# A change to a kernel

A Trainium2 kernel in Tile. Each change is traced through the code before it is run; then its result is given, and at the end why.

## The inputs

From the reference program:

~~~python
D_MODEL = 1024
BATCH = 1
SEQ = 512
DEPTH = 2
HEAD_DIM = 64
A_Q_HEADS = 8
A_KV_HEADS = 2
A_GROUP = A_Q_HEADS // A_KV_HEADS
WINDOW = 128
BLOCK = 128
ROPE_THETA = 500000.0
ROPE_DIM = HEAD_DIM // 4
A_WIDTH = A_Q_HEADS * HEAD_DIM
KV_WIDTH = A_KV_HEADS * HEAD_DIM
B_GROUPS = 8
B_GROUP_DIM = 64
B_WIDTH = B_GROUPS * B_GROUP_DIM
CHUNK = 128
EVEN_IN_WIDTH = A_WIDTH + 2 * KV_WIDTH + 2 * B_WIDTH
EVEN_MIX_WIDTH = A_WIDTH + B_WIDTH
POOL_WINDOWS = (2, 4, 8, 16)
POOL_GROUPS = len(POOL_WINDOWS)
POOL_WIDTH = D_MODEL
POOL_GROUP_DIM = POOL_WIDTH // POOL_GROUPS
MEM_LEN = 256
X_HEADS = 4
X_HEAD_DIM = D_MODEL // X_HEADS
N_EXPERTS = 16
N_EXPERT_GROUPS = 4
EXPERTS_PER_GROUP = N_EXPERTS // N_EXPERT_GROUPS
TOP_K = 2
D_EXPERT = D_MODEL // 2
ALPHA = (2.0 * DEPTH) ** 0.25
BETA = (8.0 * DEPTH) ** -0.25
LN_EPS = 1e-5
kernel_name = "hybrid_swa_sgu_pool_memxattn_groupmoe"
~~~

The reference program's inputs, by name, type and shape:

~~~text
x: float32 [1, 512, 1024]
mem: float32 [1, 256, 1024]
positions: int32 [1, 512]
router_w: float32 [1024, 16]
router_bias: float32 [16]
l0_w_in: float32 [1024, 1792]
l0_sinks: float32 [8]
l0_sgu_ln_g: float32 [512]
l0_sgu_ln_b: float32 [512]
l0_sgu_w: float32 [8, 128, 128]
l0_sgu_b: float32 [8, 128]
l0_w_out: float32 [1024, 1024]
l0_ln1_g: float32 [1024]
l0_ln1_b: float32 [1024]
l0_xq: float32 [1024, 1024]
l0_xkv: float32 [1024, 2048]
l0_xo: float32 [1024, 1024]
l0_ln2_g: float32 [1024]
l0_ln2_b: float32 [1024]
l0_e_gate: float32 [16, 1024, 512]
l0_e_up: float32 [16, 1024, 512]
l0_e_down: float32 [16, 512, 1024]
l0_ln3_g: float32 [1024]
l0_ln3_b: float32 [1024]
l1_w_in: float32 [1024, 1024]
l1_pool_w: float32 [4, 256, 256]
l1_pool_scale: float32 [1024]
l1_w_out: float32 [1024, 1024]
l1_ln1_g: float32 [1024]
l1_ln1_b: float32 [1024]
l1_xq: float32 [1024, 1024]
l1_xkv: float32 [1024, 2048]
l1_xo: float32 [1024, 1024]
l1_ln2_g: float32 [1024]
l1_ln2_b: float32 [1024]
l1_e_gate: float32 [16, 1024, 512]
l1_e_up: float32 [16, 1024, 512]
l1_e_down: float32 [16, 512, 1024]
l1_ln3_g: float32 [1024]
l1_ln3_b: float32 [1024]
~~~

## The kernel

This version passes the check below.

~~~python
import math
from contextlib import ExitStack
import concourse.bass as bass
import concourse.tile as tile
from concourse import mybir
from concourse._compat import with_exitstack
from concourse.bass import ds
from concourse.masks import make_identity
F32 = mybir.dt.float32
F32R = mybir.dt.float32r
BF = mybir.dt.bfloat16
I32 = mybir.dt.int32
AF = mybir.ActivationFunctionType
ALU = mybir.AluOpType
AX = mybir.AxisListType
PSUM = bass.MemoryType.PSUM
DRAM = bass.MemoryType.DRAM
D = 1024
KC = D // 128
SEQ = 512
NT = SEQ // 128
MEM = 256
NE = 16
DE = 512
ALPHA = 4.0 ** 0.25
EPS = 1e-5
NEG = -1.0e30
LOW = -3.0e38
SKIP = 8192
UNITS = 42
MM_BANKS = 4
MOE_DEPTH = 14
INV_FREQ = [1.0, 0.1939227432012558, 0.03760603070259094, 0.007292664609849453,
            0.0014142135623842478, 0.00027424818236552154, 5.3182957344688475e-05,
            1.0313385246263351e-05]
def two_pi_parts():
    parts, rest = [], 2.0 * math.pi
    for _ in range(3):
        m, e = math.frexp(rest)
        p = math.ldexp(math.floor(m * 256.0), e - 8)
        parts.append(p)
        rest -= p
    return parts + [rest]
def dram_rows(ap, n):
    return bass.AP(tensor=ap.tensor, offset=ap.offset, ap=[[0, 128], [1, n]])
@with_exitstack
def kernel_body(ctx: ExitStack, tc: tile.TileContext, I, out, stop=None):
    nc = tc.nc
    pool = lambda name, bufs, **kw: ctx.enter_context(tc.tile_pool(name=name, bufs=bufs, **kw))
    consts = pool("consts", 1)
    units = pool("units", UNITS)
    small = pool("small", 2)
    mmp = pool("mm", MM_BANKS, space=PSUM)
    tpp = pool("tp", 8 - MM_BANKS, space=PSUM)
    dram = pool("scratch", 1, space=DRAM)
    act = nc.scalar.activation
    vec = nc.vector
    mm = nc.tensor.matmul
    transpose = nc.tensor.transpose
    def unit(shape, dt=F32, name="u"):
        return units.tile(shape, dt, name=name, tag="u")
    def mmt(name="mm"):
        return mmp.tile([128, 512], F32, name=name, tag="mm")
    def tpt(name="tp"):
        return tpp.tile([128, 4, 128], F32, name=name, tag="tp")
    def sm(shape, dt=F32, name="sm", bufs=None):
        bufs = bufs or (1 if name[:2] in ("r_", "r4", "r1", "o_") else 2)
        return small.tile(shape, dt, name=name, tag=name, bufs=bufs)
    def tok(t):
        return slice(t * 128, (t + 1) * 128)
    class Stream:
        def __init__(self):
            self.specs, self.span, self.raw = [], {}, {}
            self.loaded = self.taken = 0
            self.depth = 8
        def plan(self, key, w):
            k, n = w.shape
            a = 1024 // n
            first = len(self.specs)
            for i in range(0, k // 128, a):
                self.specs.append((w[i * 128:(i + a) * 128].rearrange("(j p) n -> p j n", p=128), a, n))
            self.span[key] = (first, len(self.specs))
        def pump(self, upto):
            while self.loaded < min(upto, len(self.specs)):
                ap, a, n = self.specs[self.loaded]
                raw = unit([128, a, n], name="raw")
                nc.sync.dma_start(raw, ap)
                self.raw[self.loaded] = raw
                self.loaded += 1
        def take(self, key):
            first, end = self.span[key]
            assert first == self.taken, key
            parts = []
            for i in range(first, end):
                self.pump(i + 1 + self.depth)
                raw = self.raw.pop(i)
                _, a, n = self.specs[i]
                hi = unit([128, a, n], F32R, name="whi")
                act(hi, raw, AF.Copy)
                lo = unit([128, a, n], F32R, name="wlo")
                vec.tensor_sub(lo, raw, hi.bitcast(F32))
                parts += [(hi[:, j], lo[:, j]) for j in range(a)]
            self.taken = end
            return parts
    W = Stream()
    halves = lambda key, w, c0=0: [W.plan((key, n), w[:, c0 + n * 512:c0 + (n + 1) * 512]) for n in range(2)]
    def plan():
        w_in = I["l0_w_in"]
        W.plan("q", w_in[:, 0:512])
        W.plan("kv", w_in[:, 512:768])
        W.plan("bv", w_in[:, 1280:1792])
        W.plan("bu", w_in[:, 768:1280])
        halves("l0_k", I["l0_xkv"])
        for p in ("l0_", "l1_"):
            if p == "l1_":
                halves("l1_v", I["l1_xkv"], D)
                W.plan(("w_in", 1), I["l1_w_in"][:, 512:])
                W.plan(("w_in", 0), I["l1_w_in"][:, :512])
                W.plan("pool_w", I["l1_pool_w"].rearrange("g c d -> (g c) d"))
            halves(p + "w_out", I[p + "w_out"])
            if p == "l0_":
                W.plan(("l0_v", 0), I["l0_xkv"][:, D:D + 512])
            halves(p + "xq", I[p + "xq"])
            if p == "l0_":
                W.plan(("l0_v", 1), I["l0_xkv"][:, D + 512:])
            halves(p + "xo", I[p + "xo"])
            if p == "l0_":
                halves("l1_k", I["l1_xkv"])
            wg, wu, wd = I[p + "e_gate"], I[p + "e_up"], I[p + "e_down"]
            W.plan((p, "g", 0), wg[0])
            W.plan((p, "u", 0), wu[0])
            for e in range(NE):
                if e + 1 < NE:
                    W.plan((p, "g", e + 1), wg[e + 1])
                W.plan((p, "d", e), wd[e])
                if e + 1 < NE:
                    W.plan((p, "u", e + 1), wu[e + 1])
    plan()
    ident = consts.tile([128, 128], F32, name="ident")
    make_identity(nc, ident)
    X = []
    for t in range(NT):
        x = consts.tile([128, D], F32, name=f"x{t}")
        nc.sync.dma_start(x, I["x"][0, tok(t)])
        X.append(x)
    W.pump(4)
    half_neg = consts.tile([128, 16], F32, name="half_neg")
    vec.memset(half_neg, -0.5)
    class Split:
        def __init__(self, n=SEQ, name="xT"):
            self.per = 1024 // n
            self.h = [unit([128, self.per, n], F32R, name + "h") for _ in range(KC // self.per)]
            self.l = [unit([128, self.per, n], F32R, name + "l") for _ in range(KC // self.per)]
        def hi(self, k, s=slice(None)):
            return self.h[k // self.per][:, k % self.per, s]
        def lo(self, k, s=slice(None)):
            return self.l[k // self.per][:, k % self.per, s]
    def split_to(hi, lo, src):
        act(hi, src, AF.Copy)
        vec.tensor_sub(lo, src, hi.bitcast(F32))
    def transpose_split(rows, dst, t, chunks=range(KC)):
        s = tok(t)
        step = min(dst.per, 4)
        for c0 in chunks[::4]:
            tp = tpt()
            for j in range(4):
                transpose(tp[:, j], rows(c0 + j), ident)
            for j in range(0, 4, step):
                i, o = (c0 + j) // dst.per, (c0 + j) % dst.per
                split_to(dst.h[i][:, o:o + step, s], dst.l[i][:, o:o + step, s], tp[:, j:j + step])
    def x_rows(t):
        return lambda c: X[t][:, c * 128:(c + 1) * 128]
    def mm3(ps, sh, sl, mh, ml, first, last):
        mm(ps, sh, mh, start=first, stop=False)
        mm(ps, sh, ml, start=False, stop=False)
        mm(ps, sl, mh, start=False, stop=last)
    def rows_together(xT, w, n, evac):
        acc = [mmt() for _ in range(NT)]
        for k in range(KC):
            h, l = w[k]
            for t in range(NT):
                mm3(acc[t][:, :n], xT.hi(k, tok(t)), xT.lo(k, tok(t)), h, l, k == 0, k == KC - 1)
        for t in range(NT):
            evac(t, acc[t][:, :n])
    def rows_of_tile(xT, w, n, t):
        ps = mmt()[:, :n]
        for k in range(KC):
            h, l = w[k]
            mm3(ps, xT.hi(k, tok(t)), xT.lo(k, tok(t)), h, l, k == 0, k == KC - 1)
        return ps
    def cols(xT, w, evac, order=range(KC)):
        acc = [mmt() for _ in range(4)]
        for i, k in enumerate(order):
            h, l = w[k]
            for m in range(4):
                s = tok(m)
                mm3(acc[m], h[:, s], l[:, s], xT.hi(k), xT.lo(k), i == 0, i == KC - 1)
        for m in range(4):
            evac(m, acc[m])
    class Norm:
        def __init__(self, g, b):
            self.g = unit([128, D], name="ln_g")
            nc.gpsimd.dma_start(self.g, dram_rows(g, D))
            self.b = unit([128, D], name="ln_b")
            nc.gpsimd.dma_start(self.b, dram_rows(b, D))
            self.st = {}
        def stats(self, t, n):
            if t not in self.st:
                self.st[t] = sm([128, 2, 6], name="ln_st", bufs=5)
            vec.bn_stats(self.st[t][:, n], X[t][:, n * 512:(n + 1) * 512])
        def residual(self, t, n, ps):
            xs = X[t][:, n * 512:(n + 1) * 512]
            vec.scalar_tensor_tensor(xs, xs, ALPHA, ps, op0=ALU.mult, op1=ALU.add)
            self.stats(t, n)
        def norm(self, t):
            x = X[t]
            mv = sm([128, 2], name="ln_mv", bufs=4)
            vec.bn_aggr(mv, self.st[t])
            rs = sm([128, 2], name="ln_rs", bufs=4)
            vec.tensor_scalar_add(rs[:, 0:1], mv[:, 1:2], EPS)
            nc.gpsimd.tensor_tensor(rs[:, 1:2], rs[:, 0:1], half_neg[:, 0:1], op=ALU.pow)
            vec.scalar_tensor_tensor(x, x, mv[:, 0:1], self.g, op0=ALU.subtract, op1=ALU.mult)
            vec.scalar_tensor_tensor(x, x, rs[:, 1:2], self.b, op0=ALU.mult, op1=ALU.add)
    def project_and_norm(xT, key, ln, then):
        rows_together(xT, W.take((key, 0)), 512, lambda t, ps: ln.residual(t, 0, ps))
        w = W.take((key, 1))
        for t in range(NT):
            ln.residual(t, 1, rows_of_tile(xT, w, 512, t))
            ln.norm(t)
            then(t)
    def mem_split():
        mT = Split(MEM, "memT")
        for t in range(2):
            rows = unit([128, D], name="mem")
            nc.gpsimd.dma_start(rows, I["mem"][0, tok(t)])
            transpose_split(lambda c: rows[:, c * 128:(c + 1) * 128], mT, t)
        return mT
    def mem_keys(key, mT, kT):
        for n in range(2):
            w = W.take((key, n))
            for m in range(4):
                ps = mmt()[:, :MEM]
                s = tok(m)
                for k in range(KC):
                    h, l = w[k]
                    mm3(ps, h[:, s], l[:, s], mT.hi(k), mT.lo(k), k == 0, k == KC - 1)
                act(kT[n][:, m], ps, AF.Copy)
                yield
    def mem_values(key, mT, v):
        for n in range(2):
            w = W.take((key, n))
            for t in range(2):
                act(v[t][:, n * 512:(n + 1) * 512], rows_of_tile(mT, w, 512, t), AF.Copy)
                yield
    def steps(gen, n):
        for _ in range(n):
            next(gen, None)
    def rope_tables():
        pos_i = sm([128, NT], I32, name="pos_i", bufs=1)
        nc.gpsimd.dma_start(pos_i, I["positions"][0].rearrange("(t p) -> p t", p=128))
        pos = sm([128, NT], name="pos", bufs=1)
        vec.tensor_copy(pos, pos_i)
        inv = sm([128, 8], name="inv", bufs=1)
        for j, f in enumerate(INV_FREQ):
            nc.gpsimd.memset(inv[:, j:j + 1], f)
        ang = sm([128, NT, 8], name="ang", bufs=1)
        vec.tensor_tensor(ang, pos[:, :, None].to_broadcast([128, NT, 8]),
                          inv[:, None, :].to_broadcast([128, NT, 8]), op=ALU.mult)
        magic = 12582912.0
        cs = []
        for name, quarter in (("cos", 0.25), ("sin", 0.0)):
            n = sm([128, NT, 8], name="turns")
            vec.tensor_scalar(n, ang, 1.0 / (2.0 * math.pi), quarter, op0=ALU.mult, op1=ALU.add)
            vec.tensor_scalar_add(n, n, magic)
            vec.tensor_scalar_add(n, n, -magic)
            r = sm([128, NT, 8], name="angle")
            src = ang
            for p in two_pi_parts():
                vec.scalar_tensor_tensor(r, n, -p, src, op0=ALU.mult, op1=ALU.add)
                src = r
            if quarter:
                vec.tensor_scalar_add(r, r, math.pi / 2.0)
            vec.tensor_scalar(r, r, 3.1415925, -3.1415925, op0=ALU.min, op1=ALU.max)
            o = consts.tile([128, NT, 2, 8], F32, name=name)
            for i in range(2):
                act(o[:, :, i], r, AF.Sin)
            cs.append(o)
        return cs
    def even_mixer(xT):
        qr = [unit([128, 2, 512], name="q") for _ in range(2)]
        kv = unit([128, NT, 256], name="kv")
        rows_together(xT, W.take("q"), 512, lambda t, ps: act(qr[t // 2][:, t % 2], ps, AF.Copy))
        cos, sin = rope_tables()
        w = W.take("kv")
        for t in range(NT):
            act(kv[:, t], rows_of_tile(xT, w, 256, t), AF.Copy)
        sk8 = consts.tile([128, 8], F32, name="sinks8")
        nc.gpsimd.dma_start(sk8, dram_rows(I["l0_sinks"], 8))
        sk = consts.tile([128, 2, 4], F32, name="sinks")
        vec.tensor_copy(sk.rearrange("p g (a c) -> p g a c", a=2), sk8.rearrange("p (g c a) -> p g a c", g=2, c=2))
        mask = consts.tile([128, 256], F32, name="band")
        nc.gpsimd.memset(mask, 0.0)
        nc.gpsimd.affine_select(mask[:, :128], mask[:, :128], pattern=[[1, 128]], base=0, channel_multiplier=-1,
                                compare_op=ALU.is_gt, fill=NEG)
        nc.gpsimd.affine_select(mask[:, 128:], mask[:, 128:], pattern=[[-1, 128]], base=0, channel_multiplier=1,
                                compare_op=ALU.is_ge, fill=NEG)
        qT = [unit([128, 2, SEQ], name="qT") for _ in range(2)]
        kT = unit([128, 2, SEQ], name="kTd")
        bv = [unit([128, 2, 512], name="bv") for _ in range(2)]
        bu = [unit([128, 2, 512], name="bu") for _ in range(2)]
        mixA = [unit([128, 2, 512], name="mixA") for _ in range(2)]
        def rotate(t):
            hq = qr[t // 2][:, t % 2].rearrange("p (h d) -> p h d", d=64)
            hk = kv[:, t, 0:128].rearrange("p (h d) -> p h d", d=64)
            rc, rs = (sm([128, 10, 16], name="rope_" + i, bufs=1) for i in "cs")
            for h, a, b in ((hq, 0, 8), (hk, 8, 10)):
                bc = lambda x: x[:, t].rearrange("p a b -> p (a b)")[:, None, :].to_broadcast([128, b - a, 16])
                vec.tensor_tensor(rc[:, a:b], h[:, :, 0:16], bc(cos), op=ALU.mult)
                vec.tensor_tensor(rs[:, a:b], h[:, :, 0:16], bc(sin), op=ALU.mult)
                vec.tensor_tensor(h[:, :, 0:8], rc[:, a:b, 0:8], rs[:, a:b, 8:16], op=ALU.subtract)
                vec.tensor_tensor(h[:, :, 8:16], rc[:, a:b, 8:16], rs[:, a:b, 0:8], op=ALU.add)
            kd = sm([128, 2, 2, 64], name="kd")
            for i in range(2):
                vec.tensor_copy(kd[:, :, i], hk)
            tp = tpt()
            for c in range(4):
                transpose(tp[:, c], qr[t // 2][:, t % 2, c * 128:(c + 1) * 128], ident)
            for g in range(2):
                act(qT[g][:, :, tok(t)], tp[:, 2 * g:2 * g + 2], AF.Copy)
            tp = tpt()
            for g in range(2):
                transpose(tp[:, g], kd[:, g].rearrange("p a b -> p (a b)"), ident)
            act(kT[:, :, tok(t)], tp[:, 0:2], AF.Copy)
        def scores(b, g):
            s = tok(b)
            nk = 256 if b else 128
            ks = slice((b + 1) * 128 - nk, (b + 1) * 128)
            S = unit([128, 4, 256], name="S")
            for a in range(2):
                p3 = mmt().rearrange("p (c k) -> p c k", c=2)
                pr = slice(a * 64, (a + 1) * 64)
                for c in range(2):
                    mm(p3[:, c, :nk], qT[g][pr, c, s], kT[pr, g, ks], start=True, stop=True)
                vec.scalar_tensor_tensor(
                    S[:, 2 * a:2 * a + 2, :nk], p3[:, :, :nk], 0.125,
                    mask[:, None, 256 - nk:].to_broadcast([128, 2, nk]), op0=ALU.mult, op1=ALU.add)
            m = sm([128, 4], name="at_m")
            vec.tensor_reduce(m, S[:, :, :nk], axis=AX.X, op=ALU.max)
            vec.tensor_tensor(m, m, sk[:, g], op=ALU.max)
            nm = sm([128, 2, 4], name="at_nm")
            vec.tensor_scalar_mul(nm[:, 0], m, -1.0)
            vec.tensor_tensor(nm[:, 1], sk[:, g], m, op=ALU.subtract)
            den = sm([128, 3, 4], name="at_den")
            act(den[:, 1], nm[:, 1], AF.Exp)
            for i in range(4):
                act(S[:, i, :nk], S[:, i, :nk], AF.Exp, bias=nm[:, 0, i:i + 1], accum_out=den[:, 0, i:i + 1])
            vec.tensor_tensor(den[:, 2], den[:, 0], den[:, 1], op=ALU.add)
            vec.reciprocal(den[:, 2], den[:, 2])
            return b, g, S, den
        def values(b, g, S, den):
            blocks = [b - 1, b] if b else [b]
            nb = len(blocks)
            PT = unit([128, 4, 2, 128], name="PT")
            for h2 in range(2):
                tp = tpt()
                for i in range(2):
                    for kb in range(nb):
                        transpose(tp[:, 2 * i + kb], S[:, 2 * h2 + i, kb * 128:(kb + 1) * 128], ident)
                src = tp.rearrange("p (i k) q -> p i k q", i=2)[:, :, :nb]
                if h2:
                    vec.tensor_copy(PT[:, 2 * h2:2 * h2 + 2, :nb], src)
                else:
                    act(PT[:, 2 * h2:2 * h2 + 2, :nb], src, AF.Copy)
            pv = tpt("pv").rearrange("p a b -> p (a b)")
            for i in range(4):
                for j, kb in enumerate(blocks):
                    mm(pv[:, i * 64:(i + 1) * 64], PT[:, i, j], kv[:, kb, 128 + g * 64:192 + g * 64],
                       start=j == 0, stop=j == nb - 1)
            vec.tensor_tensor(
                mixA[b // 2][:, b % 2, g * 256:(g + 1) * 256].rearrange("p (c a d) -> p a c d", a=2, c=2),
                pv[:, 0:256].rearrange("p (a c d) -> p a c d", a=2, c=2),
                den[:, 2].rearrange("p (a c) -> p a c", a=2)[:, :, :, None].to_broadcast([128, 2, 2, 64]),
                op=ALU.mult)
        def dense():
            for key, dst in (("bv", bv), ("bu", bu)):
                w = W.take(key)
                for t in range(NT):
                    act(dst[t // 2][:, t % 2], rows_of_tile(xT, w, 512, t), AF.Gelu_apprx_tanh)
                    yield
        fill = dense()
        pend = None
        rotate(0)
        for b in range(NT):
            if b + 1 < NT:
                rotate(b + 1)
            for g in range(2):
                s = scores(b, g)
                steps(fill, 1)
                if pend:
                    values(*pend)
                pend = s
        gbt = unit([128, 2, 512], name="sgu_gb")
        nc.gpsimd.dma_start(gbt[:, 0], dram_rows(I["l0_sgu_ln_g"], 512))
        nc.gpsimd.dma_start(gbt[:, 1], dram_rows(I["l0_sgu_ln_b"], 512))
        bs = consts.tile([128, 8], F32, name="sgu_b")
        nc.gpsimd.dma_start(bs, I["l0_sgu_b"].rearrange("g t -> t g"))
        ws = unit([128, 8, 128], name="sgu_w")
        nc.gpsimd.dma_start(ws, I["l0_sgu_w"].rearrange("g t s -> t g s"))
        nc.gpsimd.affine_select(ws, ws, pattern=[[0, 8], [-1, 128]], base=0, channel_multiplier=1,
                                compare_op=ALU.is_ge, fill=0.0)
        values(*pend)
        wsT = unit([128, 8, 128], name="sgu_wT")
        for q in range(2):
            tp = tpt()
            for j in range(4):
                transpose(tp[:, j], ws[:, 4 * q + j], ident)
            act(wsT[:, 4 * q:4 * q + 4], tp, AF.Copy)
        memT = mem_split()
        mem_kT = [unit([128, 4, MEM], name="mkT") for _ in range(2)]
        fill = mem_keys("l0_k", memT, mem_kT)
        mT = Split(name="mixT")
        def gate(t):
            v2, u2 = bv[t // 2][:, t % 2], bu[t // 2][:, t % 2]
            v3 = v2.rearrange("p (g c) -> p g c", g=8)
            st = sm([128, 8, 6], name="sgu_st")
            mv = sm([128, 8, 2], name="sgu_mv")
            for g in range(8):
                vec.bn_stats(st[:, g], v3[:, g])
                vec.bn_aggr(mv[:, g], st[:, g])
            rs = sm([128, 2, 8], name="sgu_rs")
            vec.tensor_scalar_add(rs[:, 0], mv[:, :, 1], EPS)
            nc.gpsimd.tensor_tensor(rs[:, 1], rs[:, 0], half_neg[:, :8], op=ALU.pow)
            bc = lambda a: a[:, :, None].to_broadcast([128, 8, 64])
            vec.tensor_tensor(v3, v3, bc(mv[:, :, 0]), op=ALU.subtract)
            vec.tensor_tensor(v3, v3, bc(rs[:, 1]), op=ALU.mult)
            vec.tensor_tensor(v2, v2, gbt[:, 0], op=ALU.mult)
            vec.tensor_tensor(v2, v2, gbt[:, 1], op=ALU.add)
            ps = mmt()
            for g in range(8):
                mm(ps[:, g * 64:(g + 1) * 64], wsT[:, g], v3[:, g], start=True, stop=True)
            vec.tensor_tensor(v3, ps.rearrange("p (g c) -> p g c", g=8), bc(bs), op=ALU.add)
            vec.tensor_tensor(u2, u2, v2, op=ALU.mult)
        for t in range(NT):
            gate(t)
            transpose_split(lambda c: mixA[t // 2][:, t % 2, c * 128:(c + 1) * 128], mT, t, range(4))
            steps(fill, 2)
            transpose_split(lambda c: bu[t // 2][:, t % 2, (c - 4) * 128:(c - 3) * 128], mT, t, range(4, 8))
        steps(fill, 9)
        return mT, memT, mem_kT
    def odd_mixer(xT):
        inv = consts.tile([128, 16], F32, name="inv_count")
        for j in range(16):
            nc.gpsimd.memset(inv[:, j:j + 1], 1.0 / (j + 1))
        psc = consts.tile([128, KC], F32, name="pool_scale")
        nc.gpsimd.dma_start(psc, I["l1_pool_scale"].rearrange("(c p) -> p c", p=128))
        pT = Split(name="poolT")
        def pooled(g, h):
            win = 2 << g
            src, sh = h, 1
            while sh < win:
                d = unit([128, 2, SEQ], name="sums")
                vec.tensor_copy(d[:, :, :sh], src[:, :, :sh])
                vec.tensor_tensor(d[:, :, sh:], src[:, :, sh:], src[:, :, :SEQ - sh], op=ALU.add)
                src, sh = d, 2 * sh
            edge = src[:, :, :win - 1]
            vec.tensor_tensor(edge, edge, inv[:, None, :win - 1].to_broadcast([128, 2, win - 1]), op=ALU.mult)
            vec.tensor_tensor(edge, edge, h[:, :, :win - 1], op=ALU.subtract)
            rest = src[:, :, win - 1:]
            vec.scalar_tensor_tensor(rest, rest, 1.0 / win, h[:, :, win - 1:], op0=ALU.mult, op1=ALU.subtract)
            split_to(pT.h[g], pT.l[g], src)
        hT = {g: unit([128, 2, SEQ], name="hT") for g in (2, 3, 0, 1)}
        for n in (1, 0):
            cols(xT, W.take(("w_in", n)),
                 lambda m, ps: act(hT[2 * n + m // 2][:, m % 2], ps, AF.Copy))
            for g in (2 * n + 1, 2 * n):
                pooled(g, hT[g])
        w = W.take("pool_w")
        mT = Split(name="mapT")
        for g in (3, 2, 1, 0):
            for m in range(2):
                ps = mmt()
                for k in range(2):
                    h, l = w[2 * g + k]
                    mm3(ps, h[:, tok(m)], l[:, tok(m)], pT.hi(2 * g + k), pT.lo(2 * g + k), k == 0, k == 1)
                c = 2 * g + m
                act(mT.hi(c), ps, AF.Copy, scale=psc[:, c:c + 1])
                vec.scalar_tensor_tensor(mT.lo(c), ps, psc[:, c:c + 1], mT.hi(c).bitcast(F32),
                                         op0=ALU.mult, op1=ALU.subtract)
        return mT
    def cross_attention(xT, key, kT, v, fill):
        qT = [unit([128, 2, SEQ], name="xqT") for _ in range(4)]
        for n in range(2):
            cols(xT, W.take((key, n)), lambda m, ps: act(qT[2 * n + m // 2][:, m % 2], ps, AF.Copy))
        PT = [unit([128, 2, SEQ], name="xPT") for _ in range(4)]
        def scores(t):
            S = unit([128, 4, MEM], name="xS")
            m = sm([128, 4], name="x_m")
            nm = sm([128, 4], name="x_nm")
            den = sm([128, 2, 4], name="x_den")
            for hp in range(2):
                ps = mmt().rearrange("p (h k) -> p h k", h=2)
                for i in range(2):
                    h = 2 * hp + i
                    for j in range(2):
                        c = 2 * h + j
                        mm(ps[:, i], qT[h][:, j, tok(t)], kT[c // 4][:, c % 4], start=j == 0, stop=j == 1)
                hs = slice(2 * hp, 2 * hp + 2)
                vec.tensor_reduce(m[:, hs], ps, axis=AX.X, op=ALU.max)
                vec.tensor_scalar_mul(nm[:, hs], m[:, hs], -0.0625)
                for i in range(2):
                    h = 2 * hp + i
                    act(S[:, h], ps[:, i], AF.Exp, bias=nm[:, h:h + 1], scale=0.0625, accum_out=den[:, 0, h:h + 1])
                vec.reciprocal(den[:, 1, hs], den[:, 0, hs])
                for i in range(2):
                    h = 2 * hp + i
                    vec.tensor_scalar_mul(S[:, h], S[:, h], den[:, 1, h:h + 1])
            return S
        def turn(t, S):
            for hp in range(2):
                tp = tpt()
                for i in range(2):
                    for k in range(2):
                        transpose(tp[:, 2 * i + k], S[:, 2 * hp + i, k * 128:(k + 1) * 128], ident)
                for i in range(2):
                    (vec.tensor_copy if i else nc.scalar.copy)(PT[2 * hp + i][:, :, tok(t)], tp[:, 2 * i:2 * i + 2])
        prev = None
        for t in range(NT):
            S = scores(t)
            if prev is not None:
                turn(t - 1, prev)
            prev = S
        turn(NT - 1, prev)
        steps(fill, 9)
        oT = Split(name="oT")
        for h in range(4):
            for j in range(2):
                c = 2 * h + j
                ps = mmt()
                for k in range(2):
                    mm(ps, v[k][:, c * 128:(c + 1) * 128], PT[h][:, k], start=k == 0, stop=k == 1)
                split_to(oT.hi(c), oT.lo(c), ps)
        return oT
    class Tables:
        def __init__(self):
            self.w = consts.tile([128, KC, NE], F32, name="router_w")
            nc.gpsimd.dma_start(self.w, I["router_w"].rearrange("(k p) e -> p k e", p=128))
            self.b = consts.tile([128, NE], F32, name="router_b")
            nc.gpsimd.dma_start(self.b, dram_rows(I["router_bias"], NE))
            small_ints = dict(allow_small_or_imprecise_dtypes=True)
            self.slot = consts.tile([128, 128], F32, name="slot")
            nc.gpsimd.iota(self.slot, pattern=[[1, 128]], base=1, channel_multiplier=0, **small_ints)
            self.desc = consts.tile([128, NE], F32, name="desc")
            nc.gpsimd.iota(self.desc, pattern=[[-1, NE]], base=NE, channel_multiplier=0, **small_ints)
            self.ones = consts.tile([128, 128], BF, name="ones_b")
            nc.gpsimd.memset(self.ones, 1.0)
            self.upto = consts.tile([128, 128], BF, name="upto")
            nc.gpsimd.affine_select(self.upto, self.ones, pattern=[[1, 128]], base=0, channel_multiplier=-1,
                                    compare_op=ALU.is_ge, fill=0.0)
            self.tok = consts.tile([128, NT, NE, 5], BF, name="tokv")
            f = consts.tile([128, 2, NT], F32, name="tokf")
            nc.gpsimd.iota(f[:, 0], pattern=[[0, NT]], base=0, channel_multiplier=1, **small_ints)
            nc.gpsimd.iota(f[:, 1], pattern=[[128, NT]], base=-SKIP, channel_multiplier=0, **small_ints)
            for i in range(2):
                vec.tensor_copy(self.tok[:, :, :, i], f[:, i, :, None].to_broadcast([128, NT, NE]))
            self.xg = []
            for i in range(2):
                xg = consts.tile([128, D], F32, name=f"xg{i}")
                nc.gpsimd.memset(xg, 0.0)
                self.xg.append(xg)
    class Router:
        def __init__(self, p, tb):
            self.p, self.tb = p, tb
            self.x_dram = dram.tile([SEQ, D], F32, name=p + "x")
            self.y_dram = dram.tile([SEQ, D], F32, name=p + "y")
            self.lg = sm([128, NT, NE], name="r_lg")
            self.idx = sm([128, NE], I32, name="r_idx")
            self.ws = sm([128, NE], name="r_ws")
        def tile_in(self, t):
            nc.scalar.dma_start(self.x_dram[tok(t)], X[t])
            xa = unit([128, D], name="xa")
            act(xa, X[t], AF.Copy, scale=ALPHA)
            nc.scalar.dma_start(self.y_dram[tok(t)], xa)
            xT = unit([128, KC, 128], name="rxT")
            for q in range(2):
                tp = tpt()
                for j in range(4):
                    transpose(tp[:, j], X[t][:, (4 * q + j) * 128:(4 * q + j + 1) * 128], ident)
                act(xT[:, 4 * q:4 * q + 4], tp, AF.Copy)
            ps = tpt("lg")[:, 0, :NE]
            for k in range(KC):
                mm(ps, xT[:, k], self.tb.w[:, k], start=k == 0, stop=k == KC - 1)
            vec.tensor_copy(self.lg[:, t], ps)
        def route(self):
            tb = self.tb
            T3 = [128, NT, NE]
            lg = self.lg
            b4 = lambda a: a[:, :, None].to_broadcast(T3)
            tt, red = vec.tensor_tensor, vec.tensor_reduce
            w4 = lambda n: sm([128, NT], name="r4_" + n)
            w16 = lambda n: sm(T3, name="r16_" + n)
            mx = w4("mx")
            red(mx, lg, axis=AX.X, op=ALU.max)
            tt(lg, lg, b4(mx), op=ALU.subtract)
            sc = w16("sc")
            act(sc, lg, AF.Exp)
            total = w4("sum")
            red(total, sc, axis=AX.X, op=ALU.add)
            vec.reciprocal(total, total)
            tt(sc, sc, b4(total), op=ALU.mult)
            bi = w16("bi")
            tt(bi, sc, tb.b[:, None, :].to_broadcast(T3), op=ALU.add)
            bi4 = bi.rearrange("p t (g e) -> p t g e", e=4)
            v = [bi4[:, :, :, i] for i in range(4)]
            q = sm([128, 8, NT, 4], name="r_q")
            tt(q[:, 0], v[0], v[1], op=ALU.max)
            tt(q[:, 1], v[0], v[1], op=ALU.min)
            tt(q[:, 2], v[2], v[3], op=ALU.max)
            tt(q[:, 3], v[2], v[3], op=ALU.min)
            tt(q[:, 4], q[:, 0], q[:, 2], op=ALU.max)
            tt(q[:, 5], q[:, 0], q[:, 2], op=ALU.min)
            tt(q[:, 6], q[:, 1], q[:, 3], op=ALU.max)
            tt(q[:, 5], q[:, 5], q[:, 6], op=ALU.max)
            gs = q[:, 7]
            tt(gs, q[:, 4], q[:, 5], op=ALU.add)
            def first_max(dst, src, n, tag):
                m = w4("m" + tag)
                bc = lambda a: a[:, :, None].to_broadcast([128, NT, n])
                red(m, src, axis=AX.X, op=ALU.max)
                tt(dst, src, bc(m), op=ALU.is_equal)
                tt(dst, dst, tb.desc[:, None, :n].to_broadcast([128, NT, n]), op=ALU.mult)
                red(m, dst, axis=AX.X, op=ALU.max)
                tt(dst, dst, bc(m), op=ALU.is_equal)
            gsel = sm([128, NT, 4], name="r_gsel")
            first_max(gsel, gs, 4, "g")
            rest = sm([128, NT, 4], name="r_rest")
            vec.tensor_scalar(rest, gsel, -LOW, LOW, op0=ALU.mult, op1=ALU.add)
            mb = w16("mb")
            mb4 = mb.rearrange("p t (g e) -> p t g e", e=4)
            b44 = lambda a: a[:, :, :, None].to_broadcast([128, NT, 4, 4])
            tt(mb4, bi4, b44(gsel), op=ALU.mult)
            tt(mb4, mb4, b44(rest), op=ALU.add)
            s1, mk = w16("s1"), w16("mk")
            first_max(s1, mb, NE, "a")
            vec.scalar_tensor_tensor(mb, s1, LOW, mb, op0=ALU.mult, op1=ALU.add)
            first_max(mk, mb, NE, "b")
            tt(mk, mk, s1, op=ALU.add)
            mkb = sm(T3, BF, name="r_mkb")
            vec.tensor_copy(mkb, mk)
            cnt = tpt("cnt")
            for t in range(NT):
                o = cnt[:, 0, t * NE:(t + 1) * NE]
                for u in range(t):
                    mm(o, tb.ones, mkb[:, u], start=u == 0, stop=False)
                mm(o, tb.upto, mkb[:, t], start=t == 0, stop=True)
            tot = cnt[:, 1, :NE]
            for t in range(NT):
                mm(tot, tb.ones, mkb[:, t], start=t == 0, stop=t == NT - 1)
            wt = w16("wt")
            tt(wt, sc, mk, op=ALU.mult)
            den = w4("den")
            red(den, wt, axis=AX.X, op=ALU.add)
            vec.reciprocal(den, den)
            tt(wt, wt, b4(den), op=ALU.mult)
            for i in range(3):
                vec.tensor_copy(tb.tok[:, :, :, 2 + i], wt)
                if i < 2:
                    tt(wt, wt, tb.tok[:, :, :, 2 + i], op=ALU.subtract)
            self.pos = sm(T3, name="r_pos")
            tt(self.pos, cnt[:, 0, :NT * NE].rearrange("p (t e) -> p t e", e=NE), mk, op=ALU.mult)
            most = sm([128, 1], name="r_most")
            red(most, tot, axis=AX.X, op=ALU.max)
            self.most = sm([128, 1], I32, name="r_mosti")
            vec.tensor_copy(self.most, most)
        def one_hot(self, pos):
            oh = sm([128, NT, 128], BF, name="r_oh", bufs=2)
            vec.tensor_tensor(oh, self.tb.slot[:, None, :].to_broadcast([128, NT, 128]),
                              pos.to_broadcast([128, NT, 128]), op=ALU.is_equal)
            return oh
        def rows_of(self, idx, ws, ps):
            row = sm([128, NE], name="r_row")[:, :idx.shape[1]]
            vec.tensor_reduce(row, ps[:, :, 0:2], axis=AX.X, op=ALU.add)
            vec.tensor_scalar_add(idx, row, float(SKIP))
            vec.tensor_reduce(ws, ps[:, :, 2:5], axis=AX.X, op=ALU.add)
        def index(self, es):
            n = len(es)
            ps = tpt("idx").rearrange("p a b -> p (a b)")[:, :8 * n].rearrange("p (e c) -> p e c", c=8)
            for i, e in enumerate(es):
                oh = self.one_hot(self.pos[:, :, e:e + 1])
                for t in range(NT):
                    mm(ps[:, i, :5], oh[:, t], self.tb.tok[:, t, e], start=t == 0, stop=t == NT - 1)
            s = slice(es[0], es[0] + n)
            self.rows_of(self.idx[:, s], self.ws[:, s], ps)
        def fetch(self, xg, idx):
            nc.gpsimd.indirect_dma_start(
                out=xg, out_offset=None, in_=self.x_dram[:],
                in_offset=bass.IndirectOffsetOnAxis(ap=idx, axis=0), bounds_check=SEQ - 1, oob_is_err=False)
        def store(self, ye, idx):
            nc.gpsimd.indirect_dma_start(
                out=self.y_dram[:], out_offset=bass.IndirectOffsetOnAxis(ap=idx, axis=0),
                in_=ye, in_offset=None, bounds_check=SEQ - 1, oob_is_err=False, compute_op=ALU.add)
    def expert_rows(w, xT):
        ps = mmt()
        for k in range(KC):
            mm3(ps, xT.hi(k), xT.lo(k), *w[k], k == 0, k == KC - 1)
        return ps
    def moe(r, before_gate):
        p, tb = r.p, r.tb
        groups = {0: [0], 1: [1], 2: [2, 3], 4: [4, 5, 6, 7], 8: list(range(8, 16))}
        def fetch(e):
            if e < NE:
                r.fetch(tb.xg[e % 2], r.idx[:, e:e + 1])
        def turned(e):
            xT = Split(128, "xgT")
            transpose_split(lambda c: tb.xg[e % 2][:, c * 128:(c + 1) * 128], xT, 0)
            return xT
        def hidden(g_ps, u_ps):
            h = unit([128, DE], name="h")
            act(h, g_ps, AF.Silu)
            vec.tensor_tensor(h, h, u_ps, op=ALU.mult)
            return h
        r.index(groups[0])
        fetch(0)
        r.index(groups[1])
        fetch(1)
        xT = turned(0)
        before_gate()
        g_ps = expert_rows(W.take((p, "g", 0)), xT)
        u_ps = expert_rows(W.take((p, "u", 0)), xT)
        for e in range(NE):
            h = hidden(g_ps, u_ps)
            if e + 2 in groups:
                r.index(groups[e + 2])
            if e + 1 < NE:
                nxt = turned(e + 1)
                fetch(e + 2)
                g_ps = expert_rows(W.take((p, "g", e + 1)), nxt)
            hT = unit([128, 2, 4, 128], F32R, name="hT")
            tp = tpt()
            for j in range(4):
                transpose(tp[:, j], h[:, j * 128:(j + 1) * 128], ident)
            split_to(hT[:, 0], hT[:, 1], tp)
            w = W.take((p, "d", e))
            ye = unit([128, D], name="ye")
            acc = [mmt() for _ in range(2)]
            for k in range(4):
                for n in range(2):
                    s = slice(n * 512, (n + 1) * 512)
                    mm3(acc[n], hT[:, 0, k], hT[:, 1, k], w[k][0][:, s], w[k][1][:, s], k == 0, k == 3)
            for n in range(2):
                act(ye[:, n * 512:(n + 1) * 512], acc[n], AF.Copy, scale=r.ws[:, e:e + 1])
            r.store(ye, r.idx[:, e:e + 1])
            if e + 1 < NE:
                u_ps = expert_rows(W.take((p, "u", e + 1)), nxt)
    def overflow(r):
        p, tb = r.p, r.tb
        wg, wu, wd = I[p + "e_gate"], I[p + "e_up"], I[p + "e_down"]
        most = nc.values_load(r.most[0:1, 0:1], min_val=0, max_val=SEQ)
        with tc.If(most > 128):
            with tc.For_i(0, NE, 1) as e:
                for blk in range(1, NT):
                    pos = sm([128, NT], name="o_pos")
                    vec.tensor_scalar_add(pos, r.pos[:, :, ds(e, 1)].rearrange("p t e -> p (t e)"), -128.0 * blk)
                    oh = r.one_hot(pos[:, :, None])
                    tv = sm([128, NT, 5], BF, name="o_tv")
                    vec.tensor_copy(tv, tb.tok[:, :, ds(e, 1)].rearrange("p t e c -> p t (e c)"))
                    ps = tpt("idx")[:, 0, :5]
                    for t in range(NT):
                        mm(ps, oh[:, t], tv[:, t], start=t == 0, stop=t == NT - 1)
                    idx = sm([128, 1], I32, name="o_idx")
                    ws = sm([128, 1], name="o_ws")
                    r.rows_of(idx, ws, ps[:, None, :])
                    xg = tb.xg[0]
                    r.fetch(xg, idx)
                    xT = unit([128, KC, 128], name="rxT")
                    for q in range(2):
                        tp = tpt()
                        for j in range(4):
                            transpose(tp[:, j], xg[:, (4 * q + j) * 128:(4 * q + j + 1) * 128], ident)
                        act(xT[:, 4 * q:4 * q + 4], tp, AF.Copy)
                    acc = []
                    for w in (wg, wu):
                        ps = mmt()
                        for i in range(4):
                            raw = unit([128, 2, 512], name="raw")
                            nc.sync.dma_start(raw, w[ds(e, 1), i * 256:(i + 1) * 256].rearrange(
                                "e (j p) n -> p (e j) n", p=128))
                            for j in range(2):
                                k = 2 * i + j
                                mm(ps, xT[:, k], raw[:, j], start=k == 0, stop=k == KC - 1)
                        acc.append(ps)
                    h = unit([128, DE], name="h")
                    act(h, acc[0], AF.Silu)
                    vec.tensor_tensor(h, h, acc[1], op=ALU.mult)
                    hT = unit([128, 4, 128], name="hT")
                    tp = tpt()
                    for j in range(4):
                        transpose(tp[:, j], h[:, j * 128:(j + 1) * 128], ident)
                    act(hT, tp, AF.Copy)
                    ye = unit([128, D], name="ye")
                    acc = [mmt() for _ in range(2)]
                    for k in range(4):
                        raw = unit([128, D], name="raw")
                        nc.sync.dma_start(raw, wd[ds(e, 1), k * 128:(k + 1) * 128].rearrange("e p n -> p (e n)"))
                        for n in range(2):
                            mm(acc[n], hT[:, k], raw[:, n * 512:(n + 1) * 512], start=k == 0, stop=k == 3)
                    for n in range(2):
                        act(ye[:, n * 512:(n + 1) * 512], acc[n], AF.Copy, scale=ws)
                    r.store(ye, idx)
    def combine(r, ln, then):
        for t in range(NT):
            nc.scalar.dma_start(X[t], r.y_dram[tok(t)])
        for t in range(NT):
            for n in range(2):
                ln.stats(t, n)
            ln.norm(t)
            then(t)
    def finish():
        for t in range(NT):
            nc.sync.dma_start(out[0, tok(t)], X[t])
    def norm(p, i):
        return Norm(I[f"{p}ln{i}_g"], I[f"{p}ln{i}_b"])
    xT = Split()
    for t in range(NT):
        transpose_split(x_rows(t), xT, t)
    tb = None
    for layer in range(2):
        p = f"l{layer}_"
        if layer == 0:
            mT, memT, kT = even_mixer(xT)
            v = [unit([128, D], name="v") for _ in range(2)]
            vfill = mem_values("l0_v", memT, v)
        else:
            mT = odd_mixer(xT)
        ln = norm(p, 1)
        x1T = Split(name="x1T")
        project_and_norm(mT, p + "w_out", ln, lambda t: transpose_split(x_rows(t), x1T, t))
        if stop == p + "ln1":
            return finish()
        if layer == 0:
            steps(vfill, 2)
        oT = cross_attention(x1T, p + "xq", kT, v, vfill)
        ln = norm(p, 2)
        if layer == 0:
            tb = Tables()
        r = Router(p, tb)
        project_and_norm(oT, p + "xo", ln, r.tile_in)
        if stop == p + "ln2":
            return finish()
        W.depth = MOE_DEPTH
        r.route()
        if layer == 0:
            kT = [unit([128, 4, MEM], name="mkT") for _ in range(2)]
            kfill = mem_keys("l1_k", memT, kT)
            moe(r, lambda: steps(kfill, 9))
            v = [unit([128, D], name="v") for _ in range(2)]
            vfill = mem_values("l1_v", memT, v)
        else:
            moe(r, lambda: None)
        W.depth = 8
        ln = norm(p, 3)
        if layer == 0:
            steps(vfill, 2)
            pass
            xT = Split()
            def then(t):
                transpose_split(x_rows(t), xT, t)
            combine(r, ln, then)
            if stop == p + "ln3":
                return finish()
            steps(vfill, 9)
        else:
            pass
            combine(r, ln, lambda t: nc.sync.dma_start(out[0, tok(t)], X[t]))
_INS = ["x", "mem", "positions", "router_w", "router_bias",
        "l0_w_in", "l0_sinks", "l0_sgu_ln_g", "l0_sgu_ln_b", "l0_sgu_w", "l0_sgu_b", "l0_w_out",
        "l0_ln1_g", "l0_ln1_b", "l0_xq", "l0_xkv", "l0_xo", "l0_ln2_g", "l0_ln2_b",
        "l0_e_gate", "l0_e_up", "l0_e_down", "l0_ln3_g", "l0_ln3_b",
        "l1_w_in", "l1_pool_w", "l1_pool_scale", "l1_w_out",
        "l1_ln1_g", "l1_ln1_b", "l1_xq", "l1_xkv", "l1_xo", "l1_ln2_g", "l1_ln2_b",
        "l1_e_gate", "l1_e_up", "l1_e_down", "l1_ln3_g", "l1_ln3_b"]
_OUTS = [((1, 512, 1024), 'float32')]
def kernel(**inputs):
    import numpy as _np
    import concourse.bacc as _bacc
    import concourse.tile as _tile
    from concourse import mybir as _mybir
    from concourse.bass_utils import run_bass_kernel_spmd as _run
    nc = _bacc.Bacc("TRN2", target_bir_lowering=False, num_devices=1)
    arrays, args = {}, {}
    for name in _INS:
        a = _np.ascontiguousarray(inputs[name])
        arrays[f"in_{name}_dram"] = a
        args[name] = nc.dram_tensor(f"in_{name}_dram", a.shape, _mybir.dt.from_np(a.dtype), kind="ExternalInput").ap()
    outs = []
    for i, (shape, dtype) in enumerate(_OUTS):
        dt = _mybir.dt.from_np(_np.dtype(dtype))
        outs.append(nc.dram_tensor(f"out_{i}_dram", shape, dt, kind="ExternalOutput").ap())
    with _tile.TileContext(nc) as tc:
        kernel_body(tc, args, outs[0])
    r = _run(nc, [arrays], core_ids=[0])
    got = tuple(r.results[0][f"out_{i}_dram"] for i in range(len(_OUTS)))
    return got[0]
~~~

## The check

Each version is built for the chip and then run in the instruction-level simulator with its race detector on. The run must end, and the outputs must be finite and agree with the reference within bounds. A version can fail by a data race, a semaphore race, a deadlock, NaN or inf, wrong values, a read of memory that it has not written, or a refusal by the build. The simulator fills memory that was never written with NaN and refuses most reads of bytes that still belong to an earlier tile. Tile gives a tile its slot at its first write; tiles of one tag take their slots in the order in which the code first writes them, while other ready work may be reordered; a deadlock over slots is found when the kernel is built.

## Change 1, to the kernel above

~~~diff
--- before.py
+++ after.py
@@ -756,11 +756,10 @@
         wg, wu, wd = I[p + "e_gate"], I[p + "e_up"], I[p + "e_down"]
         most = nc.values_load(r.most[0:1, 0:1], min_val=0, max_val=SEQ)
         with tc.If(most > 128):
-            with tc.For_i(0, NE, 1) as e:
-                for blk in range(1, NT):
-                    pos = sm([128, NT], name="o_pos")
-                    vec.tensor_scalar_add(pos, r.pos[:, :, ds(e, 1)].rearrange("p t e -> p (t e)"), -128.0 * blk)
-                    oh = r.one_hot(pos[:, :, None])
+            with tc.For_i(1, NT, 1):
+                vec.tensor_scalar_add(r.pos, r.pos, -128.0)
+                with tc.For_i(0, NE, 1) as e:
+                    oh = r.one_hot(r.pos[:, :, ds(e, 1)])
                     tv = sm([128, NT, 5], BF, name="o_tv")
                     vec.tensor_copy(tv, tb.tok[:, :, ds(e, 1)].rearrange("p t e c -> p t (e c)"))
                     ps = tpt("idx")[:, 0, :5]
@@ -860,7 +859,7 @@
         ln = norm(p, 3)
         if layer == 0:
             steps(vfill, 2)
-            pass
+            overflow(r)
             xT = Split()
             def then(t):
                 transpose_split(x_rows(t), xT, t)
@@ -869,7 +868,7 @@
                 return finish()
             steps(vfill, 9)
         else:
-            pass
+            overflow(r)
             combine(r, ln, lambda t: nc.sync.dma_start(out[0, tok(t)], X[t]))
 _INS = ["x", "mem", "positions", "router_w", "router_bias",
         "l0_w_in", "l0_sinks", "l0_sgu_ln_g", "l0_sgu_ln_b", "l0_sgu_w", "l0_sgu_b", "l0_w_out",
~~~

### Trace

1. The diff, hunk by hunk.
 - Hunk 1, in `overflow`: the Python loop `for blk in range(1, NT)` inside `For_i(0, NE, 1)` becomes an outer `tc.For_i(1, NT, 1)` around an inner `tc.For_i(0, NE, 1)`. The tile `o_pos` goes. `r.pos` ([128, 4, 16] F32, tag `r_pos`, one slot) is lowered by 128 in place, and `one_hot` takes `r.pos[:, :, ds(e, 1)]`.
 - Hunk 2, layer 0: `pass` becomes `overflow(r)`, between `steps(vfill, 2)` and `combine`.
 - Hunk 3, layer 1: the same, before its `combine`.
 Besides `r.pos` and constants that it only reads, the body touches tags `u`, `mm`, `tp`, `o_tv`, `o_idx`, `o_ws`, `r_oh`, `r_row`, buffer `xg[0]`, and both DRAM scratches.

2. Are the subtracted amounts the same? The old code formed `pos - 128*blk` for blk = 1, 2, 3. The new outer loop runs for 1, 2, 3, with the subtraction once per trip outside the expert loop, so `r.pos` stands at -128, -256, -384 relative to its first value. A selected token with position 130 gives 2, then -126, then -254. It matches slot 2 in the first trip only. Position 512 gives 384, 256, 128 and matches in the last. Position 257 gives 129, then 1, then -127: one match, in the middle trip. An unselected token has 0 from `op=ALU.mult` with `mk`, and becomes -128, -256, -384. `slot` runs from 1 to 128, so it never matches. All values are small integers, exact in fp32.

3. Does anything read `r.pos` afterwards and expect the original? `index` reads it, but all groups 0, 1, 2, 4, 8 are indexed inside `moe`, which is traced before `overflow`. Layer 1 builds a new `Router`, and `route` writes its whole `pos` before use. `combine` reads only `y_dram`. The destructive update harms no reader.

4. Who orders the update against the inner reads? The write and the `one_hot` read are both Vector. Tile records access history per tile, so the read waits on the write. The next outer trip's write follows the inner loop's back edge and exit, and the default back edge is a drain with all-engine barriers. With a bare `For_i` no staggered mode is asked for.

5. Is the operand legal? `r.pos[:, :, ds(e, 1)]` is [128, 4, 1] with a register offset; `to_broadcast([128, NT, 128])` sets the last step to 0, the same shape as `self.pos[:, :, e:e+1]` in `index`. F32 offsets are multiples of 4 bytes. Dim 0 remains the partition dimension. `tensor_tensor` compares two SBUF inputs, both starting at partition 0, so the quadrant hazard does not arise. The only difference is the dynamic offset, which the old text used on the same tensor in a `tensor_scalar_add`; nothing printed limits it to that op.

6. The more important point is that `overflow` was never called before, so its whole body is new. Is each operand defined? `r.most` is written in `route` as I32 [128, 1] from `tot`, a column sum through `ones` that is equal on every partition; `r.most[0:1, 0:1]` is one integer, at most 512, inside `max_val=SEQ`. `tv` copies [128, 4, 5] BF. The matmul pairs BF `oh` with BF `tv`. `rows_of` receives `ps[:, None, :]` = [128, 1, 5], and `idx.shape[1]` is 1. An empty slot sums to 0, plus `SKIP` gives 8192, above `SEQ - 1`, and is skipped. `xg[0]` was zeroed and later filled, so skipped rows are finite.

7. Weights and PSUM in the body. The gate and up loops read `w[ds(e, 1), i*256:(i+1)*256]` as [128, 2, 512], two K chunks of 128 for four trips: k = 0..7, start at 0, stop at 7. `wd` rows k*128 for k = 0..3 give [128, 1024]. Outputs are 512 fp32, one bank. All operands of the gate, up and down matmuls are F32 on both sides. Two `mm` banks hold gate and up; two more take `acc`: four slots at most, against `MM_BANKS` = 4. `tp` uses are short, with four slots. GpSimd touches no PSUM; evacuations are ACT and Vector.

8. Can the `u` slots deadlock inside the conditional, which cannot be interleaved with outside work? In layer 0, the last `d` take leaves 14 raws ahead; `l1_v`,0 consumes 4, leaving 10 with depth 8. Also live: its hi/lo pairs (8, already last used after two steps), `memT` 4, `kT` 2, `v` 2, `ln` 2. That is at most 28 of 42. The body takes `rxT`, `raw`s, `h`, `hT`, `ye`, with raws released after their matmuls, all inside the body. Fourteen slots suffice. In layer 1 the stream is empty. No release of a needed slot lies after the `If`.

9. Space, in bytes per partition, padded to 32. Units: 42 × 4096 = 172032. Consts: ident 512, X 16384, half_neg 64, cos/sin 512, sinks 64, band 1024, sgu_b 32, inv_count 64, pool_scale 32, router_w 512, router_b 64, slot 512, desc 64, ones/upto 512, tok 640, tokf 32, xg 8192 = 29216. Small: rope set 2016, kd 2048, attention 256, sgu 640, ln 576, x_ 192, r_lg/idx/ws 384, r4 192, r16 1536, r_q 512, gsel/rest 128, mkb 128, pos 256, most 64, r_oh 2048, r_row 64 = 11040. Before: 212288. New: `o_tv` 64, `o_idx` 32, `o_ws` 32 = 128, giving 212416. The Trainium skill's SBUF page gives about 208 KiB usable. It fits with about 400 left; whatever `make_identity` may hold is not printed.

10. DRAM ordering. Each `store` accumulates into `y_dram`, and the DMA page says that an accumulate beside another access loses writes unless the earlier semaphore is awaited. `y_dram` is a tile of a DRAM pool, so Tile tracks the stores, the loop back edges drain, and `combine` reads it afterwards. Within one store valid indices are unique.

11. Is the branch taken? Without `overflow`, a 129th token of an expert would lose that expert's share and the passing version would probably be wrong. So `most > 128` is probably false for these inputs, and only the build, `values_load` and the compare are exercised. If taken, steps 2 to 10 give the right sums; plain F32 matmuls are no coarser than the split.

12. Weighing. No certain fault was found. The riskiest new access is the in-place `vec.tensor_scalar_add(r.pos, r.pos, -128.0)` inside a hardware loop, closed by the back-edge barrier and by `route` rewriting `pos` in the next layer. What remains is build risk: nested dynamic loops in an `If`, and a margin of about 400 bytes. The forecast is a pass.

Verdict before the run: it passes the check (chance of passing: 79 in 100).

### Result

The version passed the check.

## Why change 1 passed

A near version deadlocked:

~~~text
DeadlockException: Deadlock detected!
Tile rxT_6723 (needed by I-6691, BassTileConditionalBlock from kernel.py::758) is waiting for a slot of tag 'u' of pool 'units' (bufs=42); only 20 of that tag's slots are held (by ln_b_6607, ln_g_6605, memTh_1218, memTh_1219, memTl_1220, memTl_1221, mkT_3268, mkT_3269, raw_6443, raw_6449, raw_6487, raw_6493, raw_6499, raw_6505, raw_6547, raw_6553, raw_6559, raw_6565, v_6603, v_6604), but this control-flow block can't start until as many are free as its body uses.
If the tiles on a line above must be live at the same time, raise bufs= for their tag or give some of them another tag.
  line 897, in kernel: with _tile.TileContext(nc) as tc:
~~~

From that version to this one:

~~~diff
--- before.py
+++ after.py
@@ -757,5 +757,5 @@
         most = nc.values_load(r.most[0:1, 0:1], min_val=0, max_val=SEQ)
         with tc.If(most > 128):
-            for _ in range(1, NT):
+            with tc.For_i(1, NT, 1):
                 vec.tensor_scalar_add(r.pos, r.pos, -128.0)
                 with tc.For_i(0, NE, 1) as e:
~~~

The riskiest place is the `u` slot budget when `with tc.If(most > 128)` is placed. The message gives the rule: the block "can't start until as many are free as its body uses". In the near version 20 of 42 slots were held: 10 `raw`, 4 `memT`, 2 `mkT`, 2 `v`, 2 `ln`. That left 22.

One traced expert body creates 16 `u` tiles: `rxT`, 8 gate and up `raw`, `h`, `hT`, 4 down `raw` and `ye`. The near version's Python `for _ in range(1, NT)` traces it three times, 48 tiles, more than the tag's 42 slots and far above 22. That the demand counts tiles created, likely capped at `bufs`, is inferred: a demand by peak liveness would hardly differ between one copy and three in sequence. `with tc.For_i(1, NT, 1):` traces the body once, so 16 fit into 22.

The older `for blk` loop also traced three copies, but there `pass` stood in place of `overflow(r)`.

The repeated body computes the same thing because `vec.tensor_scalar_add(r.pos, r.pos, -128.0)` needs no loop index: three trips give offsets of 128, 256 and 384. Whether any run took the branch is not shown.

On a chip. No chip run of this version is shown, and a pass in the simulator leaves that open.

The trace in hindsight. The forecast was right, but the deciding step reached it with a wrong count. Step 8 asked the right question and listed the holders. Its "Fourteen slots suffice" is likely false: the body creates 16 `u` tiles, and recycling `raw` inside the body likely does not lower what the block asks for. Its "at most 28 of 42" would leave only 14, too few by that count; 8 of the 28 were hi/lo tiles it called already last used, and the near version's message shows 20 held. It never set the single traced body against three unrolled copies. Step 11's "probably false" for the branch is a guess the result does not settle. The build's acceptance settles step 9's doubt about `make_identity` and step 12's about nested dynamic loops in an `If`.

To carry over. When a Tile `If` body is enabled or its loops are restructured, count the tiles of each tag it creates, once per Python-unrolled copy and likely capped at `bufs`, against the slots free at entry; a `For_i` body counts once.
